# A change to a kernel

A Trainium2 kernel in raw Bass. Each change is traced through the code before it is run; then its result is given, and at the end why.

## The inputs

From the reference program:

~~~python
D_MODEL = 1024
BATCH = 1
SEQ = 512
DEPTH = 1
DEC_BATCH = 8
DEC_SEQ = 16
PAST_LEN = 512
CHUNK = 64
N_PREV_CHUNKS = 8
BAND = (N_PREV_CHUNKS + 1) * CHUNK
SSM_WIDTH = D_MODEL // 2
SSM_GROUP = 16
SSM_GROUPS = SSM_WIDTH // SSM_GROUP
SSM_STATE = 64
ATT_WIDTH = D_MODEL - SSM_WIDTH
ATT_HEAD_DIM = 64
ATT_HEADS = ATT_WIDTH // ATT_HEAD_DIM
REL_CLIP = 128
N_MEM = 256
MEM_HEADS = 4
MEM_HEAD_DIM = D_MODEL // MEM_HEADS
N_GROUPS = 4
EXPERTS_PER_GROUP = 8
N_EXPERTS = N_GROUPS * EXPERTS_PER_GROUP
TOP_K = 2
D_FF_EXPERT = D_MODEL // 4
EPS = 1e-6
F32 = jnp.float32
NEG_INF = -1e30
kernel_name = 'hymba_s5_chunkband_hmoe_stream_step'
~~~

The reference program's inputs, by name, type and shape:

~~~text
x_prompt: float32 [1, 512, 1024]
x_sample: float32 [8, 16, 1024]
mem_prompt: float32 [1, 256, 1024]
cache_attn_k: float32 [1, 8, 512, 8, 64]
cache_attn_v: float32 [1, 8, 512, 8, 64]
state_ssm_re: float32 [1, 8, 32, 64]
state_ssm_im: float32 [1, 8, 32, 64]
cache_mem_k: float32 [1, 8, 256, 4, 256]
cache_mem_v: float32 [1, 8, 256, 4, 256]
norm_mix: float32 [1, 1024]
w_in: float32 [1, 1024, 2048]
ssm_lambda_re: float32 [1, 32, 64]
ssm_lambda_im: float32 [1, 32, 64]
ssm_log_step: float32 [1, 32]
ssm_b_re: float32 [1, 32, 64, 16]
ssm_b_im: float32 [1, 32, 64, 16]
ssm_c_re: float32 [1, 32, 16, 64]
ssm_c_im: float32 [1, 32, 16, 64]
ssm_d: float32 [1, 512]
w_glu: float32 [1, 512, 1024]
att_q_gain: float32 [1, 64]
att_k_gain: float32 [1, 64]
att_rel_bias: float32 [1, 8, 257]
out_norm_ssm: float32 [1, 512]
out_norm_att: float32 [1, 512]
w_out: float32 [1, 1024, 1024]
norm_mem: float32 [1, 1024]
mem_in_norm: float32 [1, 1024]
w_mem_q: float32 [1, 1024, 1024]
w_mem_k: float32 [1, 1024, 1024]
w_mem_v: float32 [1, 1024, 1024]
w_mem_o: float32 [1, 1024, 1024]
mem_q_gain: float32 [1, 256]
mem_k_gain: float32 [1, 256]
norm_ffn: float32 [1, 1024]
router_g_w: float32 [1, 1024, 4]
router_g_b: float32 [1, 4]
router_e_w: float32 [1, 4, 1024, 8]
router_e_b: float32 [1, 4, 8]
exp_w_gate: float32 [1, 32, 1024, 256]
exp_w_up: float32 [1, 32, 1024, 256]
exp_w_down: float32 [1, 32, 256, 1024]
~~~

## The kernel

This version passes the check below. Parts that the changes do not touch are left out, as marked.

~~~python
from contextlib import ExitStack
import numpy as np
import concourse.bass as bass
from concourse import mybir
F32 = mybir.dt.float32
U32 = mybir.dt.uint32
I32 = mybir.dt.int32
ALU = mybir.AluOpType
ACT = mybir.ActivationFunctionType
AXX = mybir.AxisListType.X
P = 128
D = 1024
KT = D // P
TP, TS = 512, 128
NT = (TP + TS) // P
T = NT * P
NB, SQ = 8, 16
HD, NH = 64, 8
AW = NH * HD
NPAIR = NH // 2
CH = 64
REL = 128
G, GC, GS = 32, 16, 64
GP = G // 2
L = 8
NCH = T // L
PCH = TP // L
HALVES = 2
HP = GP // HALVES
NM, MH, MD = 256, 4, 256
NG, EPG = 4, 8
NE = NG * EPG
FF = 256
EPS = 1e-6
NEG = -1e30
CAP = 104
NBLK = -(-T // CAP)
NOV = (2 * T) // CAP - 1
NU = NE + NOV
TWO_PI_HI = 6.28125
TWO_PI_LO = 0.0019353071795864769
GELU_C = 0.7978845608028654
ROUND = 12582912.0
PROMPT_UNITS = [(t, h) for t in range(NT - 1) for h in range(NH)]
MEM_UNITS = [(t, h) for t in range(NT - 1) for h in range(MH)]
BAND_UNITS = len(PROMPT_UNITS) + NB
FILL = [[[], [("v", 3), ("v", 4), ("mk", 0), ("mk", 1)], []],
        [[("mk", 2), ("mk", 3)], [("mv", 0), ("mv", 1), ("mv", 2)], [("mv", 3)]]]
def pe_order():
    o = [("u", t) for t in range(NT)]
    for i in range(10):
        o.append(("qk", i))
        if i >= 2:
            o.append(("qkT", i - 2))
    o += [("v", 0), ("qkT", 8), ("v", 1), ("qkT", 9), ("v", 2)]
    o += [("UT", i) for i in range(8)]
    for hf in range(HALVES):
        o += [("G", 4 * hf + i) for i in range(4)]
        o += FILL[hf][0]
        o += [("K", 4 * hf + i) for i in range(4)]
        o += [("V", 4 * hf + i) for i in range(4)]
        o += FILL[hf][1]
        o += [("Y", 4 * hf + i) for i in range(4)]
        o += [("YT", 4 * hf + i) for i in range(4)]
        o += FILL[hf][2]
    for c in range(4):
        o += [("gg", c), ("gv", c)]
    o += [("S", 0), ("S", 1)]
    o += [("gs", c) for c in range(4)]
    n = len(PROMPT_UNITS)
    for i in range(n + 4):
        if 2 <= i < n:
            o.append(("S", i))
        if 0 <= i - 2 < n:
            o.append(("PT", i - 2))
        if i >= 4 and (i - 4) % 2 == 1 and i - 4 < n:
            o.append(("PV", (i - 4) // 2))
    for b in range(NB + 3):
        if b < NB:
            o += [("sA", b), ("sB", b)]
        if 0 <= b - 1 < NB:
            o += [("sPa", b - 1), ("sPb", b - 1)]
        if 0 <= b - 2 < NB:
            o.append(("sPV", b - 2))
        if 0 <= b - 3 < NB:
            o.append(("sO", b - 3))
    for t in range(NT + 1):
        if t < NT:
            for c in range(2):
                o += [("oS", 2 * t + c), ("oA", 2 * t + c)]
        if t == 0:
            o.append(("ss", 0))
        if t >= 1:
            o += [("x1T", 2 * t - 2), ("x1T", 2 * t - 1)]
    o += [("mkT", i) for i in range(4)]
    for i in range(12):
        if i < 10:
            o.append(("mq", i))
        if i >= 2:
            o.append(("mqT", i - 2))
    n = len(MEM_UNITS)
    for i in range(n + 3):
        if i < n:
            o.append(("mS", i))
        if 0 <= i - 2 < n:
            o.append(("mPT", i - 2))
        if 0 <= i - 3 < n:
            o.append(("mPV", i - 3))
    for i in range(7):
        if i < 4:
            o.append(("mS", n + i))
        if 0 <= i - 1 < 4:
            o.append(("mPT", n + i - 1))
        if 0 <= i - 2 < 4:
            o += [("smPV", 2 * (i - 2)), ("smPV", 2 * (i - 2) + 1)]
        if 0 <= i - 3 < 4:
            o += [("smT", 2 * (i - 3)), ("smT", 2 * (i - 3) + 1)]
    for t in range(NT + 3):
        if t < NT:
            o += [("mo", 2 * t), ("mo", 2 * t + 1)]
        if 0 <= t - 1 < NT:
            o += [("x2T", 2 * t - 2), ("x2T", 2 * t - 1)]
        if 0 <= t - 2 < NT:
            o.append(("rt", t - 2))
        if t >= 3:
            o.append(("rtT", t - 3))
    o += [("rank", 0), ("tab", 0)]
    return o
ORDER = pe_order()
NUMBER = {key: n for n, key in enumerate(ORDER)}
KINDS = sorted({k for k, _ in ORDER})
W_SLOT = {0: 0, 1: 1, 2: 2, 3: 0, 5: 2, 6: 0, 7: 2, 8: 0, 4: 2, 9: 1, 10: 0, 11: 2, 12: 1, 13: 0, 14: 2}
W_LOADS = list(W_SLOT)
W_AFTER = {3: ("u", 4), 5: None, 6: ("v", 4), 7: ("mk", 1), 8: ("mk", 3), 4: ("mv", 1), 9: ("mv", 3), 10: ("mv", 3),
           11: ("ss", 0), 12: ("oA", 8), 13: ("oA", 9), 14: ("mq", 8)}
def w_count(u):
    before = W_LOADS[:W_LOADS.index(u) + 1]
    return sum(W_SLOT[i] == W_SLOT[u] for i in before)
HT = 12288
QT = HT + KT * T
KTO = QT + NPAIR * T
VR = KTO + NPAIR * T
CONST = VR + NT * AW
R = CONST + 2560
WORDS = R + 25472
def program(nc, x_t, x_rows, mem_t, mem_rows, dense_w, exp_gu, exp_dn, ck_t, cv, cmk_t, cmv, cols, k_gain, mk_gain,
            router_w, router_b, ssm_small, ssm_bc, ssm_d, ssm_s0, rel_rev,
            y_out, k_out, v_out, mk_out, mv_out, s_out):
    ctx = ExitStack()
    with ctx:
        arena = ctx.enter_context(nc.sbuf_tensor("arena", [P, WORDS], F32))
        banks = ctx.enter_context(nc.psum_tensor("banks", [P, 8, 512], F32))
        slot_idx = ctx.enter_context(nc.sbuf_tensor("slot_idx", [P, 2 * NT], U32))
        tok_idx = ctx.enter_context(nc.sbuf_tensor("tok_idx", [P, NU], U32))
        ov_regs = ctx.enter_context(nc.sbuf_tensor("ov_regs", [P, NOV + 1], I32))
        u_dram = nc.dram_tensor("u_scratch", [T, 512], F32)
        e_dram = nc.dram_tensor("bias_scratch", [NH, P, 385], F32)
        mk_dram = nc.dram_tensor("memory_key_scratch", [NM, D], F32)
        xn_dram = nc.dram_tensor("xn_scratch", [T, D], F32)
        moe_dram = nc.dram_tensor("moe_scratch", [NU * CAP, D], F32)
        def at(off, *dims, p0=0, p1=P):
            n = int(np.prod(dims))
            v = arena[p0:p1, off:off + n]
            if len(dims) == 1:
                return v
            names = "abcd"[:len(dims)]
            s = " ".join(names)
            return v.rearrange(f"p ({s}) -> p {s}", **{k: d for k, d in zip(names, dims)})
        def sem(name):
            return ctx.enter_context(nc.semaphore(name))
        def spread(ap, shape):
            return ap.to_broadcast(shape)
        W = [at(4096 * s, 4096) for s in range(3)]
        def wdense(u):
            return W[W_SLOT[u]]
        hT = at(HT, KT, T)
        qT = at(QT, NPAIR, T)
        kT = at(KTO, NPAIR, T)
        v_rows = at(VR, NT, AW)
        pos = [CONST]
        def const(*dims):
            off = pos[0]
            pos[0] += int(np.prod(dims))
            assert pos[0] <= R
            return at(off, *dims)
        ident = const(P)
        tri = const(P)
        ones = const(P)
        colc = const(56)
        norm_mix, norm_mem, mem_in_norm, norm_ffn = (colc[:, 8 * i:8 * i + 8] for i in range(4))
        out_ssm, out_att = colc[:, 32:36], colc[:, 36:40]
        q_gain, mq_gain = colc[:, 40:41], colc[:, 41:43]
        bias_far = colc[:, 43:44]
        mq_gain4 = colc[:, 44:48]
        minus_half = const(48)
        kg = const(HD)
        mkg = const(MD)
        rw = const(KT, NG + NE)
        rb = const(NG + NE)
        bias_s = const(144)
        bias_new = const(240)
        ssx, rstd_x = const(NT), const(NT)
        ssm_, rstd_m = const(2), const(2)
        ss1, rstd_1 = const(NT), const(NT)
        ss2, rstd_2 = const(NT), const(NT)
        ssg, rstd_g = const(2 * NT), const(2 * NT)
        iota_slot = const(max(CAP, NU))
# ... lines 208 to 219 left out
        U = at(R + 2560, G, L * GC, p1=NCH)
        Yh = at(R + 2560, L, 256, p1=NCH)
        Gm = at(R + 4608, HP, 2, P)
        UT = at(R + 6656, G, NCH)
        BL = [at(R + 9216 + 1024 * i, HP, L, GC) for i in range(2)]
# ... lines 225 to 235 left out
        def small(*dims, **k):
            off = spos[0]
            spos[0] += int(np.prod(dims))
            assert spos[0] <= R + 23424
            return at(off, *dims, **k)
# ... lines 241 to 265 left out
        PT = [at(HT + 1920 + 640 * i, 5, P) for i in range(4)]
# ... lines 267 to 281 left out
        def mem_loads(b):
            return (NB // 2 if b % 4 < 2 else 0) + b // 4 + 1
# ... lines 284 to 287 left out
        def rt(*dims):
            off = rpos[0]
            rpos[0] += int(np.prod(dims))
            assert rpos[0] <= R + 15616
            return at(off, *dims)
# ... lines 293 to 315 left out
        S = {n: sem(n) for n in names}
        def bank(key):
            return banks[:, NUMBER[key] % 8, :]
        def claim(pe, key):
            n = NUMBER[key]
            if n >= 8:
                kind, i = ORDER[n - 8]
                pe.wait_ge(drained[kind], i + 1)
            return banks[:, n % 8, :]
        def done(eng, key):
            eng.wait_ge(product_ready, NUMBER[key] + 1)
        logit = rt(NT, NG + NE)
        chosen, before = rt(NT + 1, NE), rt(NT + 1, NE)
# ... lines 329 to 350 left out
        def late(i, c, n):
            return not isinstance(i, int) or 4 * i + c >= n
        def wo_rows(wo, k, c):
            return wo[c][:, k, :]
        def ssm_scalar(act, link):
            A = nc.scalar.activation
            act.wait_ge(S["ssm_landed"], 64)
            A(sm[0], par[:, 2, :], ACT.Exp).then_inc(act_ssm, 1)
            act.wait_ge(dve_ssm, 1)
            A(sm[3], sm[1], ACT.Exp).then_inc(act_ssm, 1)
            A(sm[6], sm[1], ACT.Exp, scale=float(L)).then_inc(act_ssm, 1)
            A(sm[4], sm[2], ACT.Sin).then_inc(act_ssm, 1)
            A(sm[5], sm[2], ACT.Sin, scale=0.5).then_inc(act_ssm, 1)
        act_ssm, dve_ssm = sem("ssm_functions"), sem("ssm_arguments")
        def moe_load_first(sp, e):
            if e == 0:
                done(sp, ("smT", NB - 1))
                sp.wait_ge(S["mk_stored"], 16)
            if e == 2:
                done(sp, ("mo", 9))
                sp.wait_ge(S["xn_stored0"], 48)
                sp.wait_ge(S["xn_stored1"], 32)
            sp.dma_start(gu_buf[e], exp_gu[e]).then_inc(moe[f"gu_l{e}"], 16)
            sp.dma_start(dn_buf[e], exp_dn[e]).then_inc(moe[f"dn_l{e}"], 16)
        def moe_sync(sp):
            def step(i, c):
                s = 4 * i + c
                if c >= 1:
                    e = (c + 3) % 4
                    sp.wait_ge(moe["gu_done"], s)
                    sp.dma_start(gu_buf[e], exp_gu[bass.ds(s + 3, 1)].rearrange("e p k n -> (e p) k n")).then_inc(moe[f"gu_l{e}"], 16)
                    sp.wait_ge(moe["dn_done"], 2 * s)
                    sp.dma_start(dn_buf[e], exp_dn[bass.ds(s + 3, 1)].rearrange("e p k n -> (e p) k n")).then_inc(moe[f"dn_l{e}"], 16)
                    store(i, c)
            def store(i, c):
                s = 4 * i + c
                sp.wait_ge(moe["ye_ready"], 2 * s)
                sp.dma_start(moe_dram.ap()[bass.ds((s - 1) * CAP, CAP), :], ye[(c - 1) % 2][0:CAP, :]).then_inc(moe[f"y_st{(c - 1) % 2}"], 16)
# ... lines 389 to 403 left out
        def unit_turn(ps, src, xi):
            for a in range(4):
                last = nc.tensor.transpose(ps[:, a * P:a * P + CAP], src[0:CAP, (4 * xi + a) * P:(4 * xi + a + 1) * P], ident[0:CAP, 0:CAP])
            return last
        def unit_gate_up(ps, x, w):
            for f in range(4):
                for k in range(KT):
                    last = nc.tensor.matmul(ps[:, f * P:f * P + CAP], w[:, k, f * P:(f + 1) * P], x[:, k, 0:CAP],
                                            start=(k == 0), stop=(k == KT - 1))
            return last
        def unit_down(ps, hb, w, c):
            for k in range(2):
                last = nc.tensor.matmul(ps[0:CAP, :], hb[:, k, 0:CAP], w[:, k, c * 512:(c + 1) * 512], start=(k == 0), stop=(k == 1))
            return last
        def moe_tensor(pe):
            def TX(i, c):
                e = 4 * i + c
                pe.wait_ge(moe[f"xg{c % 2}"], 32 * i + 16 * (c // 2 + 1))
                for xi in range(2):
                    if late(i, c, 2):
                        pe.wait_ge(moe["xgT_ready"], 2 * e - 3 + xi)
                    unit_turn(banks[:, 2 * (c % 2) + xi, :], xg[c % 2], xi).then_inc(moe["tx_done"], 1)
            def GU(i, c):
                e = 4 * i + c
                pe.wait_ge(moe["xgT_ready"], 2 * e + 2)
                pe.wait_ge(moe[f"gu_l{c % 4}"], 16 * i + 16 * (c // 4 + 1))
                if late(i, c, 2):
                    pe.wait_ge(moe["h_ready"], e - 1)
                unit_gate_up(banks[:, 4 + c % 2, :], xgT[c % 2], gu_buf[c % 4]).then_inc(moe["gu_done"], 1)
            def DN(i, c):
                e = 4 * i + c
                pe.wait_ge(moe["h_ready"], e + 1)
                pe.wait_ge(moe[f"dn_l{c % 4}"], 16 * i + 16 * (c // 4 + 1))
                for ch in range(2):
                    if late(i, c, 1):
                        pe.wait_ge(moe["ye_ready"], 2 * e - 1 + ch)
                    unit_down(banks[:, 6 + ch, :], h_b[c % 2], dn_buf[c % 4], ch).then_inc(moe["dn_done"], 1)
# ... lines 441 to 477 left out
            def load_w(u):
                if W_AFTER.get(u):
                    done(sp, W_AFTER[u])
                sp.dma_start(wdense(u), dense_w[u]).then_inc(w_landed[W_SLOT[u]], 16)
# ... lines 482 to 537 left out
            def load_keys(b):
                if b >= 2:
                    done(sp, ("sB", b - 2))
                elif b == 0:
                    sp.wait_ge(S["s_stored"], 16)
                    sp.wait_ge(S["k_stored0"], 32)
                    sp.wait_ge(S["k_stored1"], 48)
                    sp.wait_ge(drained["gs"], 4)
                sp.dma_start(kc[b % 2], ck_t[b]).then_inc(S[f"kc{b % 2}"], 16)
            def load_values(b):
                if b >= 2:
                    done(sp, ("sPV", b - 2))
                sp.dma_start(vc[b % 2], cv[b].rearrange("(t p) d -> p t d", p=P)).then_inc(S[f"vc{b % 2}"], 16)
# ... lines 551 to 562 left out
            def load_mem_keys(b):
                if b >= 4:
                    done(sp, ("mS", len(MEM_UNITS) + (b - 4) // 2))
                elif b >= 2:
                    done(sp, ("mq", 9))
                elif b == 1:
                    sp.wait_ge(S["mk_stored"], 16)
                    done(sp, ("mkT", 3))
                sp.dma_start(mkc[b % 4], cmk_t[b]).then_inc(S[f"kc{b % 4}"], 16)
            def load_mem_values(b):
                if b >= 4:
                    done(sp, ("smPV", 2 * (b // 2 - 2) + 1))
                elif b == 3:
                    done(sp, ("mS", len(MEM_UNITS) - 1))
                elif b == 2:
                    done(sp, ("mPV", len(MEM_UNITS) - 1))
                elif b == 1:
                    done(sp, ("mqT", 9))
                else:
                    done(sp, ("sPV", NB - 1))
                sp.dma_start(mvc[b % 4], cmv[b].rearrange("(t p) d -> p t d", p=P)).then_inc(S[f"vc{b % 4}"], 16)
# ... lines 584 to 603 left out
        def _(pe):
            def dense(key, lhs, rhs, n, k=KT):
                ps = claim(pe, key)
                for i in range(k):
                    last = nc.tensor.matmul(ps[:, 0:n], lhs(i), rhs(i), start=(i == 0), stop=(i == k - 1))
                last.then_inc(product_ready, 1)
            def w_at(u, first=True):
                if first:
                    pe.wait_ge(w_landed[W_SLOT[u]], 16 * w_count(u))
                return wdense(u).rearrange("p (k n) -> p k n", k=KT)
            def tok(t):
                return slice(t * P, (t + 1) * P)
            def qkT(i):
                ps = claim(pe, ("qkT", i)).rearrange("p (a b) -> p a b", a=4)
                pe.wait_ge(S["qk_normed"], i + 1)
                for a in range(NPAIR):
                    last = nc.tensor.transpose(ps[:, a, :], nrm[i % 2][:, a * P:(a + 1) * P], ident)
                last.then_inc(product_ready, 1)
# ... lines 622 to 639 left out
            def v_product(t):
                w = w_at(3, t == 0)
                dense(("v", t), lambda k: hT[:, k, tok(t)], lambda k: w[:, k, :], 512)
            def mem_product(kind, i):
                w = w_at((5 if kind == "mk" else 7) + i // 2, i % 2 == 0)
                if kind == "mk" and i == 0:
                    pe.wait_ge(S["memT_ready"], 1)
                dense((kind, i), lambda k: memT[:, k, tok(i % 2)], lambda k: w[:, k, :], 512)
            def fill(products):
                for kind, i in products:
                    if kind == "v":
                        v_product(i)
                    else:
                        mem_product(kind, i)
# ... lines 654 to 664 left out
            for hf in range(HALVES):
                pe.wait_ge(S["b_ready"], hf + 1)
                for i in range(4):
# ... lines 668 to 671 left out
                    last.then_inc(product_ready, 1)
                fill(FILL[hf][0])
                pe.wait_ge(S["w_ready"], hf + 1)
                for i in range(4):
# ... lines 676 to 686 left out
                for i in range(4):
# ... lines 688 to 695 left out
                    last.then_inc(product_ready, 1)
                fill(FILL[hf][1])
                pe.wait_ge(S["state_ready"], hf + 1)
                for i in range(4):
# ... lines 700 to 713 left out
                for i in range(4):
# ... lines 715 to 718 left out
                    last.then_inc(product_ready, 1)
                fill(FILL[hf][2])
            wg = w_at(4).rearrange("p k n -> p (k n)").rearrange("p (k n) -> p k n", k=4)
            pe.wait_ge(S["gelu_ready"], 2)
# ... lines 723 to 727 left out
            def scores(i):
                t, h = PROMPT_UNITS[i]
                ps = claim(pe, ("S", i))
                lo = HD * (h % 2)
                nc.tensor.matmul(ps[:, 0:P * (t + 1)], qT[lo:lo + HD, h // 2, tok(t)], kT[lo:lo + HD, h // 2, 0:P * (t + 1)],
                                 start=True, stop=True).then_inc(product_ready, 1)
# ... lines 734 to 742 left out
            def turn(kind, i, unit, tiles, first=0):
                ps = claim(pe, (kind, i)).rearrange("p (a b) -> p a b", a=4)
                pe.wait_ge(S["p_scaled"], unit + 1)
                for a in range(tiles):
                    last = nc.tensor.transpose(ps[:, a, :], Pb[unit % 3][:, (first + a) * P:(first + a + 1) * P], ident)
                last.then_inc(product_ready, 1)
# ... lines 749 to 795 left out
            def turn_rows(kind, i):
                t, hh = i // 2, i % 2
                ps = claim(pe, (kind, i)).rearrange("p (a b) -> p a b", a=4)
                for a in range(4):
                    last = nc.tensor.transpose(ps[:, a, :], xr[:, t, (4 * hh + a) * P:(4 * hh + a + 1) * P], ident)
                last.then_inc(product_ready, 1)
# ... lines 802 to 842 left out
            def mem_turn(i):
                ps = claim(pe, ("mPT", i)).rearrange("p (a b) -> p a b", a=4)
                pe.wait_ge(S["p_scaled"], BAND_UNITS + i + 1)
                for a in range(2):
                    last = nc.tensor.transpose(ps[:, a, :], mP[i % 4][:, a * P:(a + 1) * P], ident)
                last.then_inc(product_ready, 1)
# ... lines 849 to 876 left out
                    mem_turn(n + i - 1)
                if 0 <= i - 2 < 4:
                    pe.wait_ge(drained["mPT"], n + i - 1)
                    for c in range(2):
                        ps = claim(pe, ("smPV", 2 * (i - 2) + c))
                        for b2 in range(2):
                            b = 2 * (i - 2) + b2
                            pe.wait_ge(S[f"vc{b % 4}"], 16 * mem_loads(b))
                            for k in range(2):
                                last = nc.tensor.matmul(ps[64 * b2:64 * b2 + 64, :], mPT[(n + i - 2) % 4][:, k, 64 * b2:64 * b2 + 64],
                                                        mvc[b % 4][:, k, 512 * c:512 * c + 512], start=(k == 0), stop=(k == 1))
                        last.then_inc(product_ready, 1)
                if 0 <= i - 3 < 4:
                    for c in range(2):
                        j = 2 * (i - 3) + c
                        ps = claim(pe, ("smT", j)).rearrange("p (a b) -> p a b", a=4)
                        pe.wait_ge(drained["smPV"], j + 1)
                        for a in range(4):
                            last = nc.tensor.transpose(ps[:, a, :], sm_rows[(i - 3) % 2][:, (4 * c + a) * P:(4 * c + a + 1) * P], ident)
                        last.then_inc(product_ready, 1)
            wo2 = [w_at(13), w_at(14)]
            pe.wait_ge(drained["mPV"], n)
            pe.wait_ge(drained["smT"], NB)
            for t in range(NT + 3):
                if t < NT:
                    for c in range(2):
                        dense(("mo", 2 * t + c), lambda k: oT[:, k, tok(t)], lambda k: wo2[c][:, k, :], 512)
                if 0 <= t - 1 < NT:
                    for hh in range(2):
                        pe.wait_ge(drained["mo"], 2 * t - 1 + hh)
                        turn_rows("x2T", 2 * t - 2 + hh)
                if 0 <= t - 2 < NT:
                    ps = claim(pe, ("rt", t - 2))
                    pe.wait_ge(drained["x2T"], 2 * (t - 1))
                    for k in range(KT):
                        last = nc.tensor.matmul(ps[0:NG + NE, 0:P], rw[:, k, :], hT[:, k, tok(t - 2)], start=(k == 0), stop=(k == KT - 1))
                    last.then_inc(product_ready, 1)
                if t >= 3:
                    ps = claim(pe, ("rtT", t - 3))
                    pe.wait_ge(drained["rt"], t - 2)
                    nc.tensor.transpose(ps[:, 0:NG + NE], logit_t[(t - 3) % 2][0:NG + NE, :], ident[0:NG + NE, 0:NG + NE]).then_inc(product_ready, 1)
            pe.wait_ge(S["choice_ready"], 1)
            ps = claim(pe, ("rank", 0))
            n = (NT + 1) * NE
            nc.tensor.matmul(ps[:, 0:n], tri, chosen.rearrange("p t e -> p (t e)"), start=True, stop=False)
            nc.tensor.matmul(ps[:, 0:n], ones, before.rearrange("p t e -> p (t e)"), start=False, stop=True).then_inc(product_ready, 1)
            ps = claim(pe, ("tab", 0))
            pe.wait_ge(S["table_parts_ready"], 1)
            for j in range(2):
                for t in range(NT):
                    last = nc.tensor.matmul(ps[0:CAP, 0:NU], slot_hot[:, j, t, :], unit_tok[:, j, t, :],
                                            start=(j == t == 0), stop=(j == 1 and t == NT - 1))
            last.then_inc(product_ready, 1)
            moe_tensor(pe)
        @block.scalar
        def _(act):
            n_chain = [0]
            def link(ins):
                n_chain[0] += 1
                ins.then_inc(act_chain, 1)
                act.wait_ge(act_chain, n_chain[0])
            A = nc.scalar.activation
            act.wait_ge(S["x_landed"], 16)
            for t in range(NT):
                if t:
                    act.wait_ge(S["x_squared"], t)
                A(squares, x_early[:, t, :], ACT.Square, accum_out=ssx[:, t:t + 1]).then_inc(S["x_squared"], 1)
            ssm_scalar(act, link)
            act.wait_ge(S["rstd_x_ready"], 1)
            for t in range(NT):
                done(act, ("u", t))
                if t >= 2:
                    act.wait_ge(S[f"u_stored{t % 2}"], 16 * (t // 2))
                A(raw[t % 2], bank(("u", t)), ACT.Copy, scale=rstd_x[:, t:t + 1]).then_inc(drained["u"], 1)
            act.wait_ge(S["mem_landed"], 16)
            for t in range(2):
                act.wait_ge(*((S["mem_squared"], t) if t else (S["x_squared"], NT)))
                A(squares, mem_r[:, t, :], ACT.Square, accum_out=ssm_[:, t:t + 1]).then_inc(S["mem_squared"], 1)
            act.wait_ge(S["u_stored0"], 48)
            act.wait_ge(S["u_stored1"], 32)
            def qkT(i):
                done(act, ("qkT", i))
                src = bank(("qkT", i)).rearrange("p (a b) -> p a b", a=4)
                dst = (qT if i < 5 else kT)[:, :, (i % 5) * P:(i % 5 + 1) * P]
                if i < 5:
                    A(dst, src, ACT.Copy, scale=tmp48[:, 0:1]).then_inc(drained["qkT"], 1)
                else:
                    A(dst, src, ACT.Copy).then_inc(drained["qkT"], 1)
            act.wait_ge(S["hT_ready"], 3)
            for i in range(10):
                done(act, ("qk", i))
                if i >= 2:
                    act.wait_ge(S["qk_normed"], i - 1)
                A(raw[i % 2], bank(("qk", i)), ACT.Copy, scale=rstd_x[:, i % 5:i % 5 + 1]).then_inc(drained["qk"], 1)
                if i >= 2:
                    qkT(i - 2)
            def v_out_rows(t):
                done(act, ("v", t))
                A(v_rows[:, t, :], bank(("v", t)), ACT.Copy, scale=rstd_x[:, t:t + 1]).then_inc(drained["v"], 1)
            def mem_rows_out(kind, i):
                n = i if kind == "mk" else 4 + i
                done(act, (kind, i))
                if n == 0:
                    act.wait_ge(S["rstd_m_ready"], 1)
                if n >= 2:
                    act.wait_ge(S[f"m_stored{n % 2}"], 16 * (n // 2))
                A(m_stage[n % 2], bank((kind, i)), ACT.Copy, scale=rstd_m[:, i % 2:i % 2 + 1]).then_inc(drained[kind], 1)
            def fill(products):
                for kind, i in products:
                    if kind == "v":
                        v_out_rows(i)
                    else:
                        mem_rows_out(kind, i)
            for t in range(3):
                v_out_rows(t)
                if t < 2:
                    qkT(8 + t)
            act.wait_ge(S["U_landed"], 16)
            A(U.rearrange("p g (j c) -> p j g c", j=L), Uc.rearrange("p j (g c) -> p j g c", g=G), ACT.Copy).then_inc(S["U_turned"], 1)
            for i in range(8):
                done(act, ("UT", i))
                A(UT[:, 4 * i:4 * i + 4, :], bank(("UT", i)).rearrange("p (a b) -> p a b", a=4)[:, :, 0:NCH], ACT.Copy).then_inc(drained["UT"], 1)
            done(act, ("UT", 7))
            def gelu_square(hf):
                act.wait_ge(drained["YT"], 4 * hf + 4)
                A(gelu_sq[hf], y_half[hf], ACT.Square).then_inc(S["gelu_sq"], 1)
            def gelu_tanh(hf):
                act.wait_ge(S["gelu_arg"], hf + 1)
                A(gelu_sq[hf], gelu_sq[hf], ACT.Tanh, scale=GELU_C).then_inc(S["gelu_th"], 1)
            for hf in range(HALVES):
                for i in range(4):
                    done(act, ("G", 4 * hf + i))
                    if hf:
                        done(act, ("V", 3))
                    A(Gm[:, 2 * i:2 * i + 2, :, :].rearrange("p a r b -> p (a r b)"), bank(("G", 4 * hf + i)), ACT.Copy).then_inc(drained["G"], 1)
                fill(FILL[hf][0])
                for i in range(4):
                    done(act, ("V", 4 * hf + i))
                    dst = (Vr, Vi)[i % 2][:, 4 * (i // 2):4 * (i // 2) + 4, :].rearrange("p a b -> p (a b)")
                    act.wait_ge(S["w_ready"], hf + 1)
                    A(dst, bank(("V", 4 * hf + i))[:, 0:4 * NCH], ACT.Copy).then_inc(drained["V"], 1)
                fill(FILL[hf][1])
                if hf:
                    act.wait_ge(S["state_ready"], 2)
                    gelu_square(0)
                for i in range(4):
                    if hf and i == 2:
                        gelu_tanh(0)
                    done(act, ("Y", 4 * hf + i))
                    if hf:
                        done(act, ("YT", 3))
                    g2, q = i % 2, i // 2
                    dst = Yh.rearrange("p j (a g c) -> p a g j c", g=2, c=GC)[:, 4 * q:4 * q + 4, g2, :, :]
                    src = bank(("Y", 4 * hf + i)).rearrange("p (a j c) -> p a j c", a=4, c=GC)[0:NCH]
                    A(dst, src, ACT.Copy).then_inc(drained["Y"], 1)
                for i in range(4):
                    done(act, ("YT", 4 * hf + i))
                    src = bank(("YT", 4 * hf + i)).rearrange("p (a b) -> p a b", a=4)[:, :, 0:NCH]
                    dst = yT[:, 2 * hf + i // 2, :].rearrange("p (c j) -> p j c", j=L)[:, 4 * (i % 2):4 * (i % 2) + 4, :]
                    A(dst, src, ACT.Copy).then_inc(drained["YT"], 1)
            act.wait_ge(drained["YT"], 8)
            gelu_square(1)
            gelu_tanh(1)
            fill(FILL[1][2])
            act.wait_ge(S["gelu_ready"], 2)
            for c in range(4):
                done(act, ("gg", c))
                if c >= 2:
                    act.wait_ge(drained["gv"], c - 1)
                A(glu_t[c % 2], bank(("gg", c)), ACT.Tanh, scale=0.25).then_inc(drained["gg"], 1)
            def exp_unit(i, parts):
                act.wait_ge(S["row_max"], i + 1)
                if i >= 3:
                    turned(act, i - 3)
                for j, (key, n, c0) in enumerate(parts):
                    ins = A(Pb[i % 3][:, c0:c0 + n], bank(key)[:, 0:n], ACT.Exp, bias=smax[:, i % 4, 2:3],
                            accum_out=ssum[:, i % 4, j:j + 1])
                    if j < len(parts) - 1:
                        ins.then_inc(drained[key[0]], 1)
                ins.then_inc(drained[parts[-1][0][0]], 1)
            def turned(eng, i):
                n = len(PROMPT_UNITS)
                done(eng, ("PT", i) if i < n else ("sPb", i - n))
            def pt_out(kind, i, unit, tiles, first=0):
                done(act, (kind, i))
                if unit >= 4:
                    n = len(PROMPT_UNITS)
                    u = unit - 4
                    done(act, ("PV", u // 2) if u < n else ("sPV", u - n))
                src = bank((kind, i)).rearrange("p (a b) -> p a b", a=4)[:, 0:tiles, :]
                A(PT[unit % 4][:, first:first + tiles, :], src, ACT.Copy).then_inc(drained[kind], 1)
            def exp_prompt(i):
                exp_unit(i, [(("S", i), P * (PROMPT_UNITS[i][0] + 1), 0)])
            exp_prompt(0)
            exp_prompt(1)
            for c in range(4):
                done(act, ("gs", c))
                act.wait_ge(*((drained["gv"], c + 3) if c < 2 else (drained["gs"], c - 1)))
                A(glu_t[c % 2][:, 0:P], bank(("gs", c))[:, 0:P], ACT.Tanh, scale=0.25).then_inc(S["glu_th"], 1)
            n = len(PROMPT_UNITS)
            for i in range(n + 2):
                if 2 <= i < n:
                    exp_prompt(i)
                if i >= 2:
                    pt_out("PT", i - 2, i - 2, PROMPT_UNITS[i - 2][0] + 1)
            for b in range(NB + 2):
                if b < NB:
                    exp_unit(n + b, [(("sA", b), 512, 0), (("sB", b), P, 512)])
                if 0 <= b - 1 < NB:
                    pt_out("sPa", b - 1, n + b - 1, 4)
                    pt_out("sPb", b - 1, n + b - 1, 1, first=4)
                if b >= 2:
                    done(act, ("sPV", b - 2))
                    if b >= 4:
                        done(act, ("sO", b - 4))
                    A(s_rows[b % 2], bank(("sPV", b - 2))[:, 0:P], ACT.Copy).then_inc(drained["sPV"], 1)
            for t in range(NT):
                act.wait_ge(drained["oA"], 2 * t + 2)
                if t:
                    act.wait_ge(S["x_squared"], NT + t)
                A(at(R + 22528, D), xr[:, t, :], ACT.Square, accum_out=ss1[:, t:t + 1]).then_inc(S["x_squared"], 1)
            for i in range(4):
                done(act, ("mkT", i))
                src = bank(("mkT", i)).rearrange("p (a b) -> p a b", a=4)
                A(mkT[:, 4 * (i % 2):4 * (i % 2) + 4, (i // 2) * P:(i // 2 + 1) * P], src, ACT.Copy).then_inc(drained["mkT"], 1)
            act.wait_ge(S["rstd_1_ready"], 1)
            for i in range(10):
                done(act, ("mq", i))
                if i >= 2:
                    act.wait_ge(S["mq_normed"], i - 1)
                A(mraw[i % 2], bank(("mq", i)), ACT.Copy, scale=rstd_1[:, i // 2:i // 2 + 1]).then_inc(drained["mq"], 1)
            def mem_pt(i):
                done(act, ("mPT", i))
                n = len(MEM_UNITS)
                if i >= 4:
                    j = i - 4
                    done(act, ("mPV", j) if j < n else ("smPV", 2 * (j - n) + 1))
                A(mPT[i % 4], bank(("mPT", i)).rearrange("p (a b) -> p a b", a=4)[:, 0:2, :], ACT.Copy).then_inc(drained["mPT"], 1)
            n = len(MEM_UNITS)
            act.wait_ge(S["x_squared"], NT + NT)
            def mem_exp(i):
                act.wait_ge(S["row_max"], BAND_UNITS + i + 1)
                if i >= 4:
                    done(act, ("mPT", i - 4))
                A(mP[i % 4], bank(("mS", i))[:, 0:NM], ACT.Exp, bias=smax[:, i % 4, 2:3],
                  accum_out=ssum[:, i % 4, 0:1]).then_inc(drained["mS"], 1)
            for i in range(n + 2):
                if i < n:
                    mem_exp(i)
                if i >= 2:
                    mem_pt(i - 2)
            act.wait_ge(S["v_stored"], 16)
            for i in range(6):
                if i < 4:
                    mem_exp(n + i)
                if 0 <= i - 1 < 4:
                    mem_pt(n + i - 1)
                if i >= 2:
                    if i >= 4:
                        done(act, ("smT", 2 * (i - 4) + 1))
                    for c in range(2):
                        done(act, ("smPV", 2 * (i - 2) + c))
                        A(sm_rows[i % 2][:, 512 * c:512 * c + 512], bank(("smPV", 2 * (i - 2) + c)), ACT.Copy).then_inc(drained["smPV"], 1)
            def normed_rows(t):
                act.wait_ge(S["rstd_2_ready"], t + 1)
                if t >= 2:
                    act.wait_ge(S[f"xn_stored{t % 2}"], 16 * (t // 2))
                A(xn[t % 2], xr[:, t, :], ACT.Copy, scale=rstd_2[:, t:t + 1]).then_inc(S["xn_ready"], 1)
            for t in range(NT):
                act.wait_ge(drained["mo"], 2 * t + 2)
                if t:
                    act.wait_ge(S["x_squared"], 2 * NT + t)
                A(at(R + 14592, D), xr[:, t, :], ACT.Square, accum_out=ss2[:, t:t + 1]).then_inc(S["x_squared"], 1)
                if t >= 1:
                    normed_rows(t - 1)
            normed_rows(NT - 1)
            act.wait_ge(S["logits_ready"], 1)
            A(gsm[1], gsm[1], ACT.Exp).then_inc(S["choice_exp"], 1)
            act.wait_ge(S["logits_ready"], 2)
            A(rs_[4], rs_[4], ACT.Exp).then_inc(S["choice_exp"], 1)
            def TH(i, c):
                e = 4 * i + c
                act.wait_ge(moe["gu_done"], e + 1)
                if late(i, c, 2):
                    act.wait_ge(moe["h_ready"], e - 1)
                A(th_b[c % 2][:, :, 0:CAP], banks[:, 4 + c % 2, :].rearrange("p (a b) -> p a b", a=4)[:, 0:2, 0:CAP], ACT.Tanh,
                  scale=0.5).then_inc(moe["th_ready"], 1)
            def YE(i, c):
                e = 4 * i + c
                if late(i, c, 2):
                    act.wait_ge(moe[f"y_st{c % 2}"], 32 * i + 16 * (c // 2))
                for ch in range(2):
                    act.wait_ge(moe["dn_done"], 2 * e + ch + 1)
                    A(ye[c % 2][0:CAP, ch * 512:(ch + 1) * 512], banks[0:CAP, 6 + ch, :], ACT.Copy).then_inc(moe["ye_ready"], 1)
            TH(0, 0)
            for c in range(1, 5):
                TH(0, c)
                YE(0, c - 1)
            with act.Fori(1, 7) as i:
                for c in range(1, 5):
                    TH(i, c)
                    YE(i, c - 1)
            for c in range(29, 32):
                TH(0, c)
                YE(0, c - 1)
            YE(0, 31)
            nov = act.value_load(ov_regs[0:1, NOV:NOV + 1], min_val=0, max_val=NOV)
            act.wait_ge(moe["y_st0"], 16 * 16)
            with act.Fori(0, NOV) as v:
                with act.If(v < nov):
                    act.wait_ge(moe["gu_done"], NE + v + 1)
                    A(th_b[0][:, :, 0:CAP], banks[:, 4, :].rearrange("p (a b) -> p a b", a=4)[:, 0:2, 0:CAP], ACT.Tanh,
                      scale=0.5).then_inc(moe["th_ready"], 1)
                    act.wait_ge(moe["dn_done"], 2 * NE + v + 1)
                    act.wait_ge(moe["y_st0"], 16 * (NE // 2) + 16 * v)
                    A(ye[0][0:CAP, 0:512], banks[0:CAP, 6, :], ACT.Copy)
                    A(ye[0][0:CAP, 512:1024], banks[0:CAP, 7, :], ACT.Copy).then_inc(moe["ye_ready"], 1)
        @block.gpsimd
        def _(pool):
            n_chain = [0]
            g = nc.gpsimd
            def link(ins):
                n_chain[0] += 1
                ins.then_inc(pool_chain, 1)
                pool.wait_ge(pool_chain, n_chain[0])
            def rsqrt_mean(dst, src, n, count, signal, col=8):
                mean = tmp48[:, col:col + n]
                link(g.tensor_scalar(mean, src, 1.0 / count, EPS, ALU.mult, ALU.add))
                g.tensor_tensor(dst, mean, minus_half[:, 0:n], ALU.pow).then_inc(signal, 1)
            link(g.memset(minus_half, -0.5))
            link(g.memset(ident, 0.0))
            link(g.affine_select(out=ident, in_=ident, compare_op=ALU.not_equal, fill=1.0, base=0,
                                 pattern=[[-1, P]], channel_multiplier=1))
            link(g.memset(ones, 1.0))
            link(g.affine_select(out=tri, in_=ones, compare_op=ALU.is_gt, fill=0.0, base=0,
                                 pattern=[[1, P]], channel_multiplier=-1))
            link(g.iota(iota_slot, [[1, max(CAP, NU)]], base=0, channel_multiplier=0, allow_small_or_imprecise_dtypes=True))
# ... lines 1214 to 1223 left out
            def k_store(i):
                pool.wait_ge(S["qk_normed"], i + 1)
                g.dma_start(k_out[(i - 5) * P:(i - 4) * P, :], nrm[i % 2]).then_inc(S[f"k_stored{i % 2}"], 16)
# ... lines 1227 to 1233 left out
            g.dma_start(v_out.rearrange("(t p) d -> p t d", p=P), v_rows).then_inc(S["v_stored"], 16)
            for kind, dst in (("mk", mk_dram.ap()), ("mv", mv_out)):
                for i in range(4):
                    pool.wait_ge(drained[kind], i + 1)
# ... lines 1238 to 1274 left out
            def GA(i, c):
                e = 4 * i + c
                if c >= 2:
                    pool.wait_ge(moe["tx_done"], 2 * e - 2)
                col = tok_idx[0:CAP, bass.ds(e, 1)] if not isinstance(e, int) else tok_idx[0:CAP, e:e + 1]
                g.indirect_dma_start(xg[c % 2][0:CAP, :], None, xn_dram.ap(), bass.IndirectOffsetOnAxis(col, 0)).then_inc(moe[f"xg{c % 2}"], 16)
# ... lines 1281 to 1301 left out
        def _(dve):
            n_chain = [0]
            v = nc.vector
            def link(ins):
                n_chain[0] += 1
                ins.then_inc(dve_chain, 1)
                dve.wait_ge(dve_chain, n_chain[0])
            def tt(o, a, b, op):
                link(v.tensor_tensor(o, a, b, op))
            def cmul(or_, oi, ar, ai, br, bi, x, y, conj_b=False):
                v.tensor_tensor(x, ar, br, ALU.mult)
                tt(y, ai, bi, ALU.mult)
                tt(or_, x, y, ALU.add if conj_b else ALU.subtract)
                v.tensor_tensor(x, ai, br, ALU.mult)
                tt(y, ar, bi, ALU.mult)
                tt(oi, x, y, ALU.subtract if conj_b else ALU.add)
# ... lines 1318 to 1401 left out
            def phases(hf):
                s = slice(HP * hf, HP * hf + HP)
                x, y = wr, wi
                v.tensor_copy(Tr[:, :, 0], e8[0][:, s])
                link(v.tensor_copy(Ti[:, :, 0], e8[1][:, s]))
                n = 1
                while n < PCH:
                    a_, b_ = (spread(q[:, :, n - 1:n], [P, HP, n]) for q in (Tr, Ti))
                    cmul(Tr[:, :, n:2 * n], Ti[:, :, n:2 * n], Tr[:, :, 0:n], Ti[:, :, 0:n], a_, b_, x[:, :, 0:n], y[:, :, 0:n])
                    n *= 2
                link(v.tensor_copy(rho_t, spread(sm[6][:, s].unsqueeze(2), [P, HP, PCH])))
                link(v.memset(rho_t[:, :, 0], 0.0))
# ... lines 1414 to 1428 left out
            def states(hf):
# ... lines 1430 to 1451 left out
                SS = [q[:, :, PCH:NCH].rearrange("p a (b c) -> p a b c", c=2) for q in (Sr, Si)]
                VV = [q[:, :, PCH:NCH].rearrange("p a (b c) -> p a b c", c=2) for q in (Vr, Vi)]
# ... lines 1454 to 1547 left out
            def soft_out(i, kinds, two, signal):
                for kind, c in kinds:
                    dve.wait_ge(drained[kind], c)
                src = ssum[:, i % 4, 0:1]
                if two:
                    tt(src, src, ssum[:, i % 4, 1:2], ALU.add)
                v.reciprocal(ssum[:, i % 4, 3:4], src).then_inc(signal, 1)
            mem = [False]
            n = len(PROMPT_UNITS)
            def attn_in(i):
                if i < n:
                    t, h = PROMPT_UNITS[i]
                    b = bias_p[:, h, :] if t else bias_p[:, h, P:2 * P]
                    soft_in(i, [(("S", i), P * (t + 1), b, P * max(t - 1, 0))], S["row_max"])
                else:
                    b = i - n
                    soft_in(i, [(("sA", b), 512, bias_s[:, 0:P], 384),
                                (("sB", b), P, bias_new[:, 112 - SQ * b:240 - SQ * b], 0)], S["row_max"])
            def attn_out(i):
                if i < n:
                    soft_out(i, [("S", i + 1)], False, S["p_normed"])
                else:
                    soft_out(i, [("sA", i - n + 1), ("sB", i - n + 1)], True, S["p_normed"])
            def pv_out(m):
                t, h = PROMPT_UNITS[2 * m]
                done(dve, ("PV", m))
                v.tensor_copy(yaT[:, h // 2, t * P:(t + 1) * P], bank(("PV", m))[:, 0:P]).then_inc(drained["PV"], 1)
            def spv_out(b):
                done(dve, ("sO", b))
                ps = bank(("sO", b))[:, 0:P].rearrange("p (a s) -> p a s", s=SQ)
                for h2 in range(2):
                    lo = HD * h2
                    ins = v.tensor_copy(yaT[lo:lo + HD, :, TP + SQ * b:TP + SQ * b + SQ], ps[lo:lo + HD, h2:8:2, :])
                ins.then_inc(drained["sO"], 1)
# ... lines 1582 to 1601 left out
            def branch_squares(y, cols, n_sums):
                if n_sums:
                    dve.wait_ge(S["sq_ready"], n_sums)
                tt(branch_sq[:, :, cols], y[:, :, cols], y[:, :, cols], ALU.mult)
            def branch_sums(br, cols):
                v.tensor_reduce(branch_sum[br][:, cols], branch_sq[:, :, cols].rearrange("p k t -> p t k"), AXX, ALU.add
                                ).then_inc(S["sq_ready"], 1)
            def branch_scale(y, gain, cols):
                w = cols.stop - cols.start
                v.tensor_tensor(y[:, :, cols], y[:, :, cols], spread(gain.unsqueeze(2), [P, 4, w]), ALU.mult
                                ).then_inc(S["branch_scaled"], 1)
# ... lines 1613 to 1646 left out
            def turn_out(kind, i, gain):
                t, hh = i // 2, i % 2
                done(dve, (kind, i))
                v.tensor_tensor(hT[:, 4 * hh:4 * hh + 4, t * P:(t + 1) * P], bank((kind, i)).rearrange("p (a b) -> p a b", a=4),
                                spread(gain[:, 4 * hh:4 * hh + 4].unsqueeze(2), [P, 4, P]), ALU.mult).then_inc(drained[kind], 1)
# ... lines 1652 to 1683 left out
            def mqT_out(j):
                done(dve, ("mqT", j))
                v.tensor_tensor(qm[:, 4 * (j % 2):4 * (j % 2) + 4, (j // 2) * P:(j // 2 + 1) * P],
                                bank(("mqT", j)).rearrange("p (a b) -> p a b", a=4),
                                spread(mq_gain4.unsqueeze(2), [P, 4, P]), ALU.mult).then_inc(drained["mqT"], 1)
# ... lines 1689 to 1707 left out
            def mem_out(i):
                soft_out(i, [("mS", i + 1)], False, S["p_normed"])
            def mpv_out(j):
                t, h = MEM_UNITS[j]
                done(dve, ("mPV", j))
                v.tensor_copy(oT[:, 2 * h:2 * h + 2, t * P:(t + 1) * P],
                              bank(("mPV", j)).rearrange("p (a b) -> p a b", a=4)[:, 0:2, :]).then_inc(drained["mPV"], 1)
            def smt_out(i):
                for c in range(2):
                    done(dve, ("smT", 2 * i + c))
                    ps = bank(("smT", 2 * i + c)).rearrange("p (a b h s) -> p a b h s", a=4, b=2, s=SQ)
                    for q in range(2):
                        dst = oT[:, 4 * c + 2 * q:4 * c + 2 * q + 2, TP + 2 * SQ * i:TP + 2 * SQ * (i + 1)]
                        ins = v.tensor_copy(dst.rearrange("p a (b s) -> p a b s", s=SQ), ps[:, 2 * q:2 * q + 2, :, 2 * c + q, :])
                    ins.then_inc(drained["smT"], 1)
            def mem_in(i):
                if i >= 4:
                    dve.wait_ge(S["p_scaled"], BAND_UNITS + i - 3)
                soft_in(i, [(("mS", i), NM, None, 0)], S["row_max"])
# ... lines 1727 to 1778 left out
            def first(mask, idx, iota, n, shape, onehot, scratch):
                link(v.scalar_tensor_tensor(scratch, mask, -64.0, spread(iota.unsqueeze(1), shape), ALU.mult, ALU.add))
                link(v.tensor_reduce(idx, scratch, AXX, ALU.min))
                link(v.tensor_scalar(idx, idx, 64.0, None, ALU.add))
                tt(onehot, spread(iota.unsqueeze(1), shape), spread(idx.unsqueeze(2), shape), ALU.is_equal)
# ... lines 1784 to 1851 left out
            def xg_out(src, dst, xi):
                return v.tensor_tensor(dst[:, 4 * xi:4 * xi + 4, 0:CAP], src.rearrange("p (a b) -> p a b", a=4)[:, :, 0:CAP],
                                       spread(norm_ffn[:, 4 * xi:4 * xi + 4].unsqueeze(2), [P, 4, CAP]), ALU.mult)
            def gated(ps, th, hb, a_done):
                b4 = ps.rearrange("p (a b) -> p a b", a=4)
                v.scalar_tensor_tensor(a_b[:, :, 0:CAP], th[:, :, 0:CAP], 1.0, b4[:, 0:2, 0:CAP], ALU.add, ALU.mult).then_inc(moe_a, 1)
                dve.wait_ge(moe_a, a_done)
                return v.scalar_tensor_tensor(hb[:, :, 0:CAP], a_b[:, :, 0:CAP], 0.5, b4[:, 2:4, 0:CAP], ALU.mult, ALU.mult)
            def XT(i, c):
                e = 4 * i + c
                if late(i, c, 2):
                    dve.wait_ge(moe["gu_done"], e - 1)
                for xi in range(2):
                    dve.wait_ge(moe["tx_done"], 2 * e + xi + 1)
                    xg_out(banks[:, 2 * (c % 2) + xi, :], xgT[c % 2], xi).then_inc(moe["xgT_ready"], 1)
            def H(i, c):
                e = 4 * i + c
                dve.wait_ge(moe["th_ready"], e + 1)
                if late(i, c, 2):
                    dve.wait_ge(moe["dn_done"], 2 * e - 2)
                if late(i, c, 1):
                    dve.wait_ge(moe["h_ready"], e)
                gated(banks[:, 4 + c % 2, :], th_b[c % 2], h_b[c % 2], e + 1).then_inc(moe["h_ready"], 1)
# ... lines 1875 to 1903 left out
_INS = ["x_t", "x_rows", "mem_t", "mem_rows", "dense_w", "exp_gu", "exp_dn", "ck_t", "cv", "cmk_t", "cmv", "cols", "k_gain",
        "mk_gain", "router_w", "router_b", "ssm_small", "ssm_bc", "ssm_d", "ssm_s0", "rel_rev"]
_OUTS = [("y", (T, D)), ("k", (T, AW)), ("v", (T, AW)), ("mk", (NM, D)), ("mv", (NM, D)), ("s", (P, 2, GP, NB + 1))]
def kernel(**inputs):
# ... lines 1908 to 1910 left out
    def tiles(a, n):
        return a.reshape(-1, P, n).transpose(1, 0, 2)
    def col(a):
        return a.reshape(-1, P).T
# ... lines 1915 to 1955 left out
    for name in _INS:
        a = np.ascontiguousarray(arrays[name])
        sent[f"in_{name}"] = a
        ins[name] = nc.dram_tensor(f"in_{name}", a.shape, mybir.dt.from_np(a.dtype), kind="ExternalInput").ap()
    for name, shape in _OUTS:
        outs[f"{name}_out"] = nc.dram_tensor(f"out_{name}", shape, F32, kind="ExternalOutput").ap()
    program(nc, **ins, **outs)
    got = run_bass_kernel_spmd(nc, [sent], core_ids=[0]).results[0]
    y, k, v, mk, mv, s = (np.asarray(got[f"out_{name}"]) for name, _ in _OUTS)
    s = s.reshape(2, GS, 2, GP, NB + 1).transpose(2, 4, 3, 0, 1).reshape(2, NB + 1, G, GS)
    heads = lambda a, *lead: a.reshape(*lead, NH, HD)
    return (y[:TP].reshape(1, TP, D), y[TP:].reshape(NB, SQ, D),
            heads(k[:TP], 1, 1, TP), heads(v[:TP], 1, 1, TP), s[0, 0:1][None], s[1, 0:1][None],
            mk.reshape(1, 1, NM, MH, MD), mv.reshape(1, 1, NM, MH, MD),
            heads(k[TP:], 1, NB, SQ), heads(v[TP:], 1, NB, SQ), s[0, 1:][None], s[1, 1:][None])
~~~

## The check

Each version is built for the chip and then run in the instruction-level simulator with its race detector on. The run must end, and the outputs must be finite and agree with the reference within bounds. A version can fail by a data race, a semaphore race, a deadlock, NaN or inf, wrong values, a read of memory that it has not written, or a refusal by the build. The simulator fills memory that was never written with NaN and refuses most reads of bytes that still belong to an earlier tile. The race detector takes semaphore waits and drains, with what follows from them, as order. Queue order serves between TensorE's matmuls and transposes, except in the row-tile case below; on another engine it does not order a compute instruction's write after an earlier compute instruction's read, whatever the distance. It also counts as data races, when nothing orders them, two engines on one PSUM bank and 32-partition quadrant, reads included; two matmuls from different row tiles of one tiling mode into one bank and quadrant; and two Pool instructions in which different Q7 cores both read or both write the same 16 partitions, the cores being counted from each operand's start partition. A wait on an engine's compute instruction covers its earlier compute instructions. Most reads of SBUF or PSUM bytes last written under another tensor's name are refused, padding included.

## Change 1, to the kernel above

~~~diff
--- before.py
+++ after.py
@@ -44,7 +44,7 @@
 PROMPT_UNITS = [(t, h) for t in range(NT - 1) for h in range(NH)]
 MEM_UNITS = [(t, h) for t in range(NT - 1) for h in range(MH)]
 BAND_UNITS = len(PROMPT_UNITS) + NB
-FILL = [[[], [("v", 3), ("v", 4), ("mk", 0), ("mk", 1)], []],
+FILL = [[[], [("v", 3), ("v", 4), ("mk", 0)], [("mk", 1)]],
         [[("mk", 2), ("mk", 3)], [("mv", 0), ("mv", 1), ("mv", 2)], [("mv", 3)]]]
 def pe_order():
     o = [("u", t) for t in range(NT)]
@@ -1034,6 +1034,8 @@
                     src = bank(("YT", 4 * hf + i)).rearrange("p (a b) -> p a b", a=4)[:, :, 0:NCH]
                     dst = yT[:, 2 * hf + i // 2, :].rearrange("p (c j) -> p j c", j=L)[:, 4 * (i % 2):4 * (i % 2) + 4, :]
                     A(dst, src, ACT.Copy).then_inc(drained["YT"], 1)
+                if hf == 0:
+                    fill(FILL[hf][2])
             act.wait_ge(drained["YT"], 8)
             gelu_square(1)
             gelu_tanh(1)
~~~

### Trace

1. The diff.
Hunk 1 moves `("mk", 1)` from `FILL[0][1]` to `FILL[0][2]`. `pe_order`, `NUMBER`, the bank `n % 8`, and PE's and ACT's fill lists follow from this.
Hunk 2 adds `if hf == 0: fill(FILL[hf][2])` to ACT after the YT drains. It touches `m_stage[1]`, `rstd_m` and `drained["mk"]`.

2. Positions, counted from `("G", 0)` = 0: G0-3 0..3, K 4..7, V 8..11, v3 12, v4 13, mk0 14. Y0-3 become 15..18 (were 16..19), YT0-3 19..22 (were 20..23), and mk1 23 (was 15). G4 stays at 24, and everything after it is unmoved. mk1 moves by 8, so it keeps its bank; the eight Y and YT products each move down one bank.

3. Does PE issue in that order? `product_ready` counts products, so the issue order must equal ORDER. PE has `fill(FILL[hf][2])` inside the `hf` loop, after the YT loop's `last.then_inc(product_ready, 1)`. `pe_order` has `o += FILL[hf][2]` after YT. The two agree for hf 0 (mk1) and hf 1 (mv3).

4. Does ACT drain mk1 exactly once and in kind order? The old ACT code called `fill(FILL[1][2])` only after the loop, and never `FILL[0][2]`, which was empty. The added call supplies it for hf 0. At hf 1 the guard is false, and the call after `gelu_tanh(1)` drains mv3 once. `drained["mk"]` goes 1 at mk0, 2 at mk1, then 3 and 4 from `FILL[1][0]`: the order that `claim` assumes.

5. Claims by hand. Y0 (15) waits for K3, Y1 for V0, Y3 for V2, YT0 for V3, YT1 for v3, YT2 for v4, YT3 for mk0, and mk1 (23) for Y0. ACT drains V, v3, v4 and mk0 before Y, so none of these needs a later ACT step. G4 waits for Y1, G7 for YT0, mk2 for YT1, mk3 for YT2, K4 for YT3, K5 (31) for mk1. ACT reaches mk1 before `done(act, ("G", 4))`. No cycle forms between PE and ACT.

6. Could the weaker claims on Y lose an ordering? Y0 formerly waited for V0 drained and now waits for K3. Its operands come behind `pe.wait_ge(S["state_ready"], hf + 1)`; the Y matmuls themselves are left out. Each reused bank still has its own prior product's drain as its wait, so two engines do not meet on a bank through `claim`.

7. Does mk1 still find its weight? It uses W5 in slot 2, and `w_at(5, False)` skips the wait. mk0 on the same PE queue already waited for `w_count(5)`. The overwrite by W7 is held by `W_AFTER[7] = ("mk", 1)`, and `done(sp, ...)` takes the new number. Thus slot 2 is not refilled before mk1 completes. mv0 then waits for W7 as before.

8. Can SP stall on that later wait? W7's load now waits past YT3. A deadlock would need a later SP transfer required by Y or YT of half 0. The full SP order around these loads is left out. The printed needs of Y are `state_ready` and of YT the Y rows; no printed line shows a load for them after W7.

9. Pool waits for `drained["mk"]` 2, then 3 and 4, in one loop. mk2 already lay after G4, so work after that loop could not have fed half 0. The delayed mk1 store holds nothing there that the printed lines show.

10. `m_stage[1]`: mk1 has n = 1, so `if n >= 2` asks for no store. It is the first stage write in that slot. mk3 has n = 3 and waits for `m_stored1` >= 16, which is mk1's store. `rstd_m_ready` was awaited at n = 0 on the same engine. The store reads after `pool.wait_ge(drained[kind], i + 1)`.

11. Lifetimes: `memT` is read through mv3 anyway, so reading token tile 1 later adds no later last use. Gm and Yh rewrites in half 1 follow `done(act, ("V", 3))` and `done(act, ("YT", 3))`, and ACT has already passed YT3 by then. `gelu_square(0)` keeps `drained["YT"]` >= 4.

12. Weighing: no fault emerges from the printed order. The riskiest access is mk1's late read of weight slot 2, closed by `7: ("mk", 1)` through `done(sp, W_AFTER[u])`; the missing ACT drain is closed by the added `fill`. What remains is an unseen SP or DVE wait. The forecast is a pass.

Verdict before the run: it passes the check (chance of passing: 90 in 100).

### Result

The version passed the check.

## Why change 1 passed

A near version deadlocked:

~~~text
DeadlockException: Deadlock detected!
simulate(): machine quiescent with 47 timeline(s) still parked — deadlock:
  core 0 I-1045: parked on SemWait { wait: SyncWait { sync_type: semaphore, id: 116, ant_name: Some("drained_mk"), wait_mode: sem_ge_imm, wait_value: Some(4), wait_reg: None }, receive_overhead_ns: 29 }
  core 0 I-171: parked on SemWait { wait: SyncWait { sync_type: semaphore, id: 100, ant_name: Some("product_ready"), wait_mode: sem_ge_imm, wait_value: Some(76), wait_reg: None }, receive_overhead_ns: 0 }
[cut]
~~~

From that version to this one:

~~~diff
--- before.py
+++ after.py
@@ -1035,4 +1035,6 @@
                     dst = yT[:, 2 * hf + i // 2, :].rearrange("p (c j) -> p j c", j=L)[:, 4 * (i % 2):4 * (i % 2) + 4, :]
                     A(dst, src, ACT.Copy).then_inc(drained["YT"], 1)
+                if hf == 0:
+                    fill(FILL[hf][2])
             act.wait_ge(drained["YT"], 8)
             gelu_square(1)
~~~

The place most easily broken is ScalarE's drain of mk1. `FILL[0][2]` was empty before, and after the loop ScalarE calls only `fill(FILL[1][2])`. PE issues `fill(FILL[hf][2])` inside the half loop, so without the added `if hf == 0:` call, mk1 would be produced and never drained.

The near version lacks exactly those two lines. Its `drained_mk` then reaches only 3 (mk0, mk2, mk3), so a wait for 4 is never met. The printed lines show two waits of that value: Pool's `pool.wait_ge(drained[kind], i + 1)` at mk3, and PE's `claim` for V7, which sits eight after mk3. I-1045 is likely one of these.

With G0 at number 36, V7 is 73 and mv1 is 75. PE stops before V7, so `product_ready` cannot reach 76. I-171 waits for 76, likely the load of weight block 4, held by `4: ("mv", 1)`.

With the call, the counts run 1, 2, 3, 4 in ORDER's sequence, because ScalarE drains mk1 after the YT drains and before G4, where `pe_order` puts it. The deciding rule comes from the code: `claim` and the stores wait on a count per kind, so each product must be drained once, in its kind's order. The message confirms it.

On a chip. No chip run of this version is shown, and a pass in the simulator leaves that open.

The trace in hindsight. The forecast was right. Step 4 decided it: the added call drains mk1 once, and the `drained["mk"]` sequence 1, 2, 3, 4 follows; step 5 showed that no claim cycle forms. The recounted offsets (mk0 14, mk1 23, G4 24, K5 31 behind mk1) agree. Step 6 rested on left-out Y matmuls, and step 8 on the left-out order of SP's loads. The pass settles both doubts for the simulator: SP does not stall on the later `("mk", 1)` wait, and the weaker Y claims lose no needed order. Step 12 ranked the weight slot as the riskiest access, while the near run shows that the drain was the line at stake; the trace did name that drain as closed by the added `fill`.

To carry over. When a product moves to a list slot that was empty, check that the producing engine and the draining engine both walk that slot, at the place in the order which the per-kind counts assume.
